# A change to a kernel

A Trainium2 kernel in raw Bass. Each change is traced through the code before it is run; then its result is given, and at the end why.

## The inputs

From the reference program:

~~~python
D_MODEL = 1024
BATCH = 1
SEQ = 256
DEPTH = 2
N_MIXERS = 4
RMS_EPS = 1e-6
D_FF = ((8 * D_MODEL // 3 + 255) // 256) * 256
DA_HEAD_DIM = 64
DA_HEADS = D_MODEL // (2 * DA_HEAD_DIM)
DA_QBLOCK = 128
RT_HEADS = 4
RT_KEY_DIM = D_MODEL // RT_HEADS
RT_VAL_DIM = 2 * RT_KEY_DIM
RT_CHUNK = 128
SG_WIDTH = 3 * D_MODEL
SG_GROUPS = 8
SG_CHUNK = 128
LRU_WIDTH = ((4 * D_MODEL // 3 + 255) // 256) * 256
LRU_BLOCK = 128
LRU_BLOCKS = LRU_WIDTH // LRU_BLOCK
CONV_WIDTH = 4
RG_C = 8.0
DEPTH_2 = 1
CHUNK = 64
N_PAST_CHUNKS = 8
BAND = (N_PAST_CHUNKS + 1) * CHUNK
ATT_HEADS = 8
ATT_HEAD_DIM = 64
ATT_WIDTH = ATT_HEADS * ATT_HEAD_DIM
MAX_REL = 256
N_REL = 2 * MAX_REL + 1
DN_HEADS = 4
DN_HEAD_DIM = 128
DN_WIDTH = DN_HEADS * DN_HEAD_DIM
CONV_K = 4
D_FF_2 = 4 * D_MODEL
EPS = 1e-6
SPLITS = [ATT_WIDTH, 2 * ATT_WIDTH, 3 * ATT_WIDTH,
          3 * ATT_WIDTH + 3 * DN_WIDTH,
          3 * ATT_WIDTH + 4 * DN_WIDTH,
          3 * ATT_WIDTH + 4 * DN_WIDTH + DN_HEADS]
def setup_inputs(seed=0):
    out = dict(first_inputs(seed))
    for name, value in second_inputs(seed + 1).items():
        if name != "x":
            out[name + "_2"] = value
    return out
def setup_inputs(seed=0):
    import zlib
    import numpy as np
    out = dict(_drawn_inputs(seed))
    spreads = {}
    factors = {'ffn1_norm': 2.981,
     'ffn2_norm': 4.856,
     'da_q_gain': 2.907,
     'da_k_gain': 2.851,
     'da_subln': 3.195,
     'rt_subln': 32.218,
     'att_q_gain_2': 3.797,
     'att_k_gain_2': 3.771,
     'att_out_gain_2': 21.867,
     'dn_out_gain_2': 32.512,
     'rel_bias_2': 7.787,
     'dn_a_log_2': 5.125,
     'ffn_norm_gain_2': 8.0}
    for name, (base, spread) in spreads.items():
        noise = np.random.default_rng([zlib.crc32(name.encode()), seed]).standard_normal(out[name].shape)
        drawn = base * np.exp(spread * noise) if base else spread * noise
        out[name] = __import__('jax').numpy.asarray(drawn.astype(out[name].dtype))
    for name, factor in factors.items():
        out[name] = (out[name] * factor).astype(out[name].dtype)
    return out
~~~

## The kernel

This version passes the check below. Parts that the changes do not touch are left out, as marked.

~~~python
from contextlib import ExitStack
import numpy as np
import concourse.bass as bass
from concourse import mybir
ALU = mybir.AluOpType
ACT = mybir.ActivationFunctionType
AX_X = mybir.AxisListType.X
F32 = mybir.dt.float32
F32R = mybir.dt.float32r
P = 128
T = 256
D = 1024
KD = D // P
EPS = 1e-6
RING = 3
# ... lines 16 to 18 left out
DA_H, DA_DH = 8, 64
LAM_INIT = 0.8 - 0.6 * float(np.exp(-0.3 * 0))
RT_H, RT_DK, RT_DV = 4, 256, 512
AT_H, AT_DH, N_REL, MAX_REL = 8, 64, 513, 256
CHUNK = 64
DN_H, DN_D, CONV_K = 4, 128, 4
FF2 = 4096
FF2C = FF2 // 512
LEVELS = 6
MASKED = -1e30
# ... lines 29 to 36 stand in the diff
    table = np.zeros((P, C_END), np.float32)
# ... lines 38 to 47 stand in the diff
    gamma = 1.0 - 2.0 ** (-5.0 - np.arange(RT_H, dtype=np.float64))
    decay = np.where(dist[:, None, :] >= 0, gamma[None, :, None] ** np.maximum(dist, 0)[:, None, :], 0.0)
    return {
        "c_table": table,
        "c_flip": np.ascontiguousarray(table[:, C_IDENT:C_IDENT + P][:, ::-1]),
# ... lines 53 to 55 left out
def first_then_second_block(nc, A, out):
    ctx = ExitStack()
    with ctx:
# ... lines 59 to 66 left out
        xg = sb("xg", [P, 2, D])
# ... lines 68 to 73 left out
        square = hid[:, :, :].rearrange("p t n -> p (t n)")
# ... lines 75 to 78 left out
        table = sb("table", [P, C_END])
        room = sb("room", [P, 2 * 6144])
# ... lines 81 to 105 left out
        da_proj, at = carve(0, 2, 3072)
        prob, at = carve(at, 2, 2, 384)
        prob1, at = carve(at, 384)
        mixed, at = carve(at, 2, 384)
        mixT, at = carve(at, 384)
        head_out, at = carve(at, 2, P)
        da_lam, at = carve(at, 4, DA_DH)
        lam_prod, at = carve(at, 2, DA_DH)
        subln, at = carve(at, P)
        rt_q, at = carve(0, 2, D)
        rt_k, at = carve(at, 2, D)
        rt_v, at = carve(at, 2, RT_H * RT_DV)
        rt_g, at = carve(at, 2, RT_H * RT_DV)
# ... lines 119 to 127 left out
        mx_dn, at = carve(0, 3, 2, 512)
        mx_gate, at = carve(at, 2, 512)
        mx_att, at = carve(at, 3, 2, 512)
        free = at
        conv_in, at = carve(at, 12, CONV_K - 1 + T)
        conv_v, at = carve(at, 4, T)
        conv_out = [qT[:, 4:8, :], kT[:, 4:8, :], conv_v]
        dn_qhT, dn_khT = qT[:, 4:8, :], kT[:, 4:8, :]
# ... lines 136 to 140 left out
        def by_pair(ap):
            return ap.rearrange("p (u n) -> p u n", u=8)
        def flat(ap):
# ... lines 144 to 162 stand in the diff
        dn_gain = gains[:, 0, 640:768]
        conv_w = sb("conv_w", [P, CONV_K * 12])
        a_log = sb("a_log", [P, DN_H])
# ... lines 166 to 171 left out
        (ab, zz, ez, uu, ln, dd, gg, beta, dec, etail, edec, bed, dn_ss, dn_rstd, att_ss, att_rs) = (
# ... lines 173 to 179 left out
        bank = [ctx.enter_context(nc.psum_tensor(f"bank{i}", [P, 512], F32)) for i in range(8)]
        ident = table[:, C_IDENT:C_IDENT + P]
# ... lines 182 to 201 left out
        dve_chain = sem("dve_chain")
# ... lines 203 to 252 left out
        mx_rows = sem("mx_rows")
        mx_diff = sem("mx_diff")
        mx_exprow = sem("mx_exprow")
        mx_masked = sem("mx_masked")
# ... lines 257 to 272 left out
        mx_gram = sem("mx_gram")
        mx_attT = sem("mx_attT")
        mx_N0 = sem("mx_N0")
        mx_N0T = sem("mx_N0T")
        mx_inv0 = sem("mx_inv0")
        mx_MT = sem("mx_MT")
        mx_Y = sem("mx_Y")
        mx_Ysb = sem("mx_Ysb")
        mx_Z = sem("mx_Z")
        mx_inv = sem("mx_inv")
        mx_val = sem("mx_val")
        mx_valsb = sem("mx_valsb")
# ... lines 285 to 319 left out
        FFN_BLOCKS = 3 * FFC
# ... lines 321 to 338 left out
            return tensor[:, 4 * (q // 2):4 * (q // 2) + 4, (q % 2) * P:(q % 2) * P + P]
        def by_four(ap):
# ... lines 341 to 352 stand in the diff
            return ap.unsqueeze(2).to_broadcast([P, ap.shape[1], P])
        def used(eng, n, turns=0):
# ... lines 355 to 357 left out
        def _(sp):
            def claim(n, turns):
                sp.wait_ge(lo_ready, n + 1 + RING * turns)
            def load_in_pair(n, w, j, c, turns=0):
                claim(n, turns)
                rows = w.rearrange("(j k p) n -> j p k n", k=4, p=P)[j]
                dst = raw[:, n % RING, :].rearrange("p (k h n) -> p k h n", k=4, h=2)
# ... lines 365 to 367 left out
            def load_in(n, w, j, col, turns=0):
                claim(n, turns)
                rows = w.rearrange("(j k p) n -> j p k n", k=4, p=P)[j]
                dst = raw[:, n % RING, :].rearrange("p (k n) -> p k n", k=4)
# ... lines 372 to 384 left out
            def load_first_half(kh):
                rows = ffn_weights[0][0].rearrange("(j k p) n -> j p k n", k=4, p=P)[0]
                dst = raw[:, 0, :].rearrange("p (k h n) -> p k h n", k=4, h=2)
# ... lines 388 to 432 left out
            def load_mix():
                w = A["w_in_2"][0].rearrange("(k p) n -> p k n", p=P)
                sp.dma_start(tail_w[:, :, :], w[:, :, 3584:3592]).then_inc(mx_small, 16)
                for dst, src in ((a_log, A["dn_a_log_2"][0]), (dt_bias, A["dn_dt_bias_2"][0])):
                    sp.dma_start(dst[:, :], src.partition_broadcast(P)).then_inc(mx_small, 16)
# ... lines 438 to 471 left out
        def _(act):
# ... lines 473 to 706 left out
            def mix():
# ... lines 708 to 720 left out
                def silu(s):
                    act.wait_ge(mx_conv, 12 * s + 12)
                    act.activation(flat(conv_out[s]), flat(conv_out[s]), ACT.Silu).then_inc(mx_silu, 1)
# ... lines 724 to 728 left out
                def squares(s):
# ... lines 730 to 732 left out
                    act.activation(flat(sq8), flat(dn_tok[s]), ACT.Square).then_inc(mx_dnsq, 1)
# ... lines 734 to 742 left out
                def turned_probabilities(h):
# ... lines 744 to 746 left out
                    act.activation(probT, bank[2][:, 0:384], ACT.Copy).then_inc(mx_PT, 1)
# ... lines 748 to 762 left out
                dst = [mx_dn[:, m, :, :] for m in range(3)] + [mx_att[:, m, :, :] for m in range(3)] + [mx_gate]
                def read(m):
                    read_chunk(n0, 18, m, dst[m], ACT.Silu if m == 6 else ACT.Copy, mx_pair[m])
                for m in range(3):
                    split(n0 + 2 * m + 2)
                    split(n0 + 2 * m + 3)
                    if m == 0:
                        act.wait_ge(mx_small, MX_SMALL)
                        act.activation(tail_hi[:, :, :], tail_w[:, :, :], ACT.Copy).then_inc(mx_tail_hi, 1)
                    read(m)
                act.wait_ge(mx_tail, 1)
                act.activation(tail_row, bank[6][0:8, 0:T], ACT.Copy).then_inc(mx_tail_sb, 1)
# ... lines 775 to 780 left out
                act.activation(conv_w[:, :], bank[7][:, 0:48], ACT.Copy).then_inc(mx_convw, 1)
# ... lines 782 to 804 left out
                act.wait_ge(mx_dec, 1)
                act.activation(edec, dec, ACT.Exp).then_inc(mx_etail, 1)
# ... lines 807 to 813 stand in the diff
                split(n0 + 13)
                tokens(0)
# ... lines 816 to 821 left out
                for c in range(2):
                    act.wait_ge(mx_aT_psum, 2 * c + 1)
                    act.activation(flat(qT[:, 2 * c:2 * c + 2, :]), bank[2 - 2 * c][:, :], ACT.Copy, scale=att_gain[:, 0:1])\
                        .then_inc(mx_aq, 1)
                for s in range(2):
                    for t in range(2):
                        act.wait_ge(mx_back_psum, 2 * s + t + 1)
                        act.activation((dn_qhT, dn_khT)[s][:, :, t * P:t * P + P], by_four(bank[4 + s * 2 + t][:, :]),
                                       ACT.Copy).then_inc(mx_back, 1)
                probabilities(0)
# ... lines 832 to 840 stand in the diff
                    probabilities(n + 1)
                act.wait_ge(mx_val, 1)
                for b in range(2):
                    act.activation(flat(quarter(dn_val, b)), bank[4 + b][:, :], ACT.Copy).then_inc(mx_valsb, 1)
# ... lines 845 to 854 left out
                act.activation(square[:, 0:512], bank[4][:, :], ACT.Square).then_inc(mx_osq, 1)
                turned_output(0, 0)
                act.wait_ge(mx_O, 4)
                act.activation(square[:, 512:1024], bank[5][:, :], ACT.Square).then_inc(mx_osq, 1)
# ... lines 859 to 864 left out
            act.dma_start(ident, A["c_table"][:, C_IDENT:C_IDENT + P]).then_inc(table_full, 16)
# ... lines 866 to 869 left out
            act.dma_start(table[:, P:], A["c_table"][:, P:]).then_inc(table_full, 16)
# ... lines 871 to 887 left out
        def _(pool):
            chain = [0]
            def link(ins):
                chain[0] += 1
                ins.then_inc(pool_chain, 1)
                pool.wait_ge(pool_chain, chain[0])
# ... lines 894 to 897 left out
            def split(n):
                pool.wait_ge(lo_ready, RING + n)
                pool.wait_ge(hi_ready, n + 1)
                pool.tensor_tensor(w_lo[:, n % RING, :], raw[:, n % RING, :], w_hi[:, n % RING, :].bitcast(F32),
                                   ALU.subtract).then_inc(lo_ready, 1)
            def da():
# ... lines 904 to 911 left out
                def q_squares(half):
                    pool.wait_ge(proj_read, 6 + 2 * (3 * half + 1))
                    if half:
                        pool.wait_ge(qk_sumsq, 4)
                    for t in range(2):
                        q = da_proj[:, t, half * 512:half * 512 + 512]
                        pool.tensor_tensor(xg[:, t, 0:512], q, q, ALU.mult).then_inc(qk_square, 1)
# ... lines 919 to 959 left out
            def mix():
# ... lines 961 to 965 left out
                pool.memset(bias[0:CHUNK, :, 0:CHUNK], MASKED).then_inc(mx_bias, 1)
                pool.wait_ge(mx_bias, 17)
                def att_squares(s):
# ... lines 969 to 976 left out
                    link(pool.tensor_scalar(att_ss[:, at], att_ss[:, at], 1.0 / AT_DH, EPS, ALU.mult, ALU.add))
# ... lines 978 to 980 left out
                for s in range(2):
                    pool.wait_ge(mx_dnss, s + 1)
                    link(pool.tensor_scalar(dn_ss[:, s, :], dn_ss[:, s, :], EPS, None, ALU.add))
                    ins = pool.tensor_tensor(dn_rstd[:, s, :], dn_ss[:, s, :], neghalf[:, 0:8], ALU.pow)
                    if s == 0:
                        link(ins)
                        ins = pool.tensor_scalar(dn_rstd[:, 0, :], dn_rstd[:, 0, :], DN_D ** -0.5, None, ALU.mult)
                    ins.then_inc(mx_dnr, 1)
                pool.wait_ge(mx_back_psum, 4)
# ... lines 990 to 1003 stand in the diff
                                           .then_inc(mx_gate_gain, 1)
                pool.wait_ge(mx_aoss, 2)
                link(pool.tensor_scalar(meansq[:, :], head_ss[:, :], 1.0 / 512, EPS, ALU.mult, ALU.add))
                pool.tensor_tensor(head_rstd[:, :], meansq[:, :], neghalf[:, 0:2], ALU.pow).then_inc(mx_aor, 1)
                pool.wait_ge(mx_oss, 2)
                link(pool.tensor_scalar(dn_ss[:, 0, :], dn_ss[:, 0, :], 1.0 / DN_D, EPS, ALU.mult, ALU.add))
                pool.tensor_tensor(dn_rstd[:, 0, :], dn_ss[:, 0, :], neghalf[:, 0:8], ALU.pow).then_inc(mx_or, 1)
            link(pool.memset(neghalf[:, :], -0.5))
# ... lines 1012 to 1020 left out
        def _(dve):
            chain = [0]
            def link(ins):
                chain[0] += 1
                ins.then_inc(dve_chain, 1)
                dve.wait_ge(dve_chain, chain[0])
            def mark(ins):
                chain[0] += 1
                ins.then_inc(dve_chain, 1)
                return chain[0]
            def split(n, turns=0):
                dve.wait_ge(hi_ready, n + 1 + RING * turns)
                dve.tensor_tensor(w_lo[:, n % RING, :], raw[:, n % RING, :], w_hi[:, n % RING, :].bitcast(F32),
                                  ALU.subtract).then_inc(lo_ready, 1)
# ... lines 1035 to 1069 left out
            def norm(g, scale=None, n=None):
                def lo(q):
                    dve.wait_ge(xt_hi_ready, 4 * g + q + 1)
                    dve.tensor_tensor(turned(xT_lo, q), by_four(bank[4 + q][:, :]), turned(xT_hi, q).bitcast(F32),
                                      ALU.subtract).then_inc(xt_lo_ready, 1)
# ... lines 1075 to 1172 left out
                def maxima(i):
                    for m in range(2):
                        dve.wait_ge(scores_ready, 2 * i + m + 1)
                        if i >= 2 and m == 0:
                            dve.wait_ge(da_exp, 4 * (i - 1))
                        for b in range(2):
                            cols = slice(0, P) if b == 0 else slice(P, 384)
                            dve.tensor_reduce(neg_max[:, i % 2, 2 * m + b:2 * m + b + 1], bank[6 + m][:, cols],
                                              AX_X, ALU.max, negate=True).then_inc(da_max, 1)
# ... lines 1182 to 1275 left out
            def mix():
# ... lines 1277 to 1279 left out
                def log_decay():
# ... lines 1281 to 1283 left out
                    dve.reciprocal(beta, beta).then_inc(mx_beta, 1)
# ... lines 1285 to 1298 left out
                def convolve(s):
                    dve.wait_ge(mx_conv_in, s + 1)
                    dve.wait_ge(mx_conv_in2, s + 1)
                    for j in range(1, CONV_K):
                        for k in range(4):
# ... lines 1304 to 1308 left out
                            dst = conv_out[s][:, k, :]
                            dve.scalar_tensor_tensor(dst, conv_in[:, c, j:j + T], conv_w[:, 12 * j + c:12 * j + c + 1],
                                                     dst, ALU.mult, ALU.add).then_inc(mx_conv, 1)
# ... lines 1312 to 1315 left out
                def att_normalise(s):
                    dve.wait_ge(qk_rnorm, 8 + s + 1)
                    for t in range(2):
                        u = 2 * s + t
                        qk = mx_att[:, s, t, :].rearrange("p (g d) -> p g d", d=AT_DH)
                        dve.tensor_tensor(qk, qk, att_rs[:, 8 * u:8 * u + 8].unsqueeze(2).to_broadcast([P, 8, AT_DH]),
                                          ALU.mult).then_inc(qk_normed, 1)
# ... lines 1323 to 1333 stand in the diff
                        cols = slice(0, P) if b == 0 else slice(P, 384)
                        dve.tensor_reduce(att_max[:, i, b:b + 1], bank[i % 2][:, cols], AX_X, ALU.max, negate=True)\
                            .then_inc(mx_max, 1)
                def att_out(g):
                    dve.wait_ge(mx_P, 8 * g + 8)
                    link(dve.reciprocal(att_recip[:, :, 4 * g:4 * g + 4], att_sum[:, :, 4 * g:4 * g + 4]))
                    dve.wait_ge(mx_AV, 4 * g + 4)
                    for t in range(2):
                        dve.tensor_tensor(att_y[:, t, g * 256:g * 256 + 256].rearrange("p (g d) -> p g d", d=AT_DH),
                                          bank[3][:, :].rearrange("p (h t d) -> p t h d", h=4, t=2)[:, t],
                                          att_recip[:, t, 4 * g:4 * g + 4].unsqueeze(2).to_broadcast([P, 4, AT_DH]),
                                          ALU.mult).then_inc(mx_ao, 1)
                def recur(n):
                    t, r = n // 2, slice(n % 2 * CHUNK, n % 2 * CHUNK + CHUNK)
                    val = flat(quarter(dn_val, t))[r, :]
                    if n == 0:
                        dve.wait_ge(mx_valsb, 4)
                        dve.tensor_copy(dn_vnew[r, :], val).then_inc(mx_vnew, 1)
                    else:
# ... lines 1353 to 1355 left out
                        dve.tensor_tensor(dn_vnew[r, :], val, bank[6][r, :], ALU.subtract).then_inc(mx_vnew, 1)
# ... lines 1357 to 1389 left out
                dve.tensor_copy(dec, bank[6][:, 16:24]).then_inc(mx_dec, 1)
# ... lines 1391 to 1393 left out
                split(n0 + 12)
                dve.wait_ge(mx_dec, 1)
# ... lines 1396 to 1404 stand in the diff
                link(dve.tensor_tensor(bed, beta, edec, ALU.mult))
                att_sum_squares(2)
                att_sum_squares(3)
                dve.wait_ge(table_full, 32)
                dve.wait_ge(mx_exprow, 3)
# ... lines 1410 to 1418 stand in the diff
                for t in range(2):
                    dve.wait_ge(mx_tok_psum, 4 + t + 1)
                    dve.tensor_tensor(quarter(dn_vbeta, t), by_four(bank[4 + t][:, :]), wide(beta[:, 4 * t:4 * t + 4]), ALU.mult)\
# ... lines 1422 to 1427 left out
                for c in range(2):
                    dve.wait_ge(mx_aT_psum, 2 * c + 2)
                    dve.tensor_scalar(flat(kT[:, 2 * c:2 * c + 2, :]), bank[3 - 2 * c][:, :], att_gain[:, 1:2], None,
# ... lines 1431 to 1480 stand in the diff
                recur(1)
                att_out(1)
                recur(2)
                dve.wait_ge(mx_aor, 1)
# ... lines 1485 to 1489 left out
                def turned_output(p, b):
                    for t in range(2):
                        dve.wait_ge(yT_hi, 8 + 2 * p + t + 1)
                        at = (slice(None), slice(4 * p, 4 * p + 4), slice(t * P, t * P + P))
                        dve.tensor_tensor(xT_lo[at], by_four(bank[b + t][:, :]), xT_hi[at].bitcast(F32), ALU.subtract)\
# ... lines 1495 to 1527 left out
        def _(pe):
# ... lines 1529 to 1534 left out
            def turn(g, q):
                pe.wait_ge(xg_ready, 4 * g + q + 1)
                for k in range(4):
                    at = (q // 2) * 512 + k * P
                    tr = pe.transpose(bank[4 + q][:, k * P:k * P + P], xg[:, q % 2, at:at + P], ident)
                tr.then_inc(xt_psum, 1)
            def in_block(n, j, banks, turns=0, norm=None, done=None):
# ... lines 1542 to 1546 left out
                for t in range(2):
# ... lines 1548 to 1557 left out
                    if j == 1 and t == 0:
                        mm.then_inc(done, 1)
                mm.then_inc(wt_used, 1)
# ... lines 1561 to 1792 left out
            def rt():
                n0, n1 = first["rt_in"], first["rt_out"]
                project(n0, 6, 4, 6)
                for m in range(6, 12):
                    h = m - 8
                    pe.wait_ge(proj_read, 6 + 2 * (6 + (m - 1 if m >= 8 else 3 + m - 5)))
                    for j in range(2):
                        in_block(n0 + 2 * m + j, j, 2 * rt_pair[m], done=proj_done)
                        if h < 0:
                            c = 2 * (m - 6) + j
                            for s, src in enumerate((rt_q, rt_k)):
                                if c:
                                    pe.wait_ge((qT_ready, kT_ready)[s], 4 + c)
                                for k in range(2):
                                    for t in range(2):
                                        at = (2 * c + k) * P
                                        tr = pe.transpose(bank[6 + s][:, k * T + t * P:k * T + t * P + P],
                                                          src[:, t, at:at + P], ident)
                                tr.then_inc(qk_turned, 1)
                        elif j == 0:
# ... lines 1813 to 1817 left out
                            for cols, keys, queries in ((slice(0, T), slice(0, P), slice(0, T)),
                                                        (slice(T, 384), slice(P, T), slice(P, T))):
                                for k in range(2):
                                    mm = pe.matmul(bank[6][:, cols], kT[:, 2 * h + k, keys], qT[:, 2 * h + k, queries],
                                                   start=k == 0, stop=k == 1)
                            mm.then_inc(scores_ready, 1)
# ... lines 1824 to 1833 left out
                def turn_y(h):
# ... lines 1835 to 1837 left out
                    for t in range(2):
                        for k in range(4):
                            at = h * 512 + k * P
                            tr = pe.transpose(bank[6 + t][:, k * P:k * P + P], rt_g[:, t, at:at + P], ident)
                        tr.then_inc(yT_psum, 1)
# ... lines 1843 to 1852 left out
            def mix():
                n0, n1 = first["mix_in"], first["mix_out"]
                def tail():
                    pe.wait_ge(mx_tail_lo, 1)
                    for k in range(KD):
                        mm = split_product(bank[6][0:8, 0:T], tail_hi[:, k, :], tail_lo[:, k, :], xT_hi[:, k, :],
                                           xT_lo[:, k, :], k == 0, k == KD - 1)
                    mm.then_inc(mx_tail, 1)
                    pe.wait_ge(mx_small, MX_SMALL)
                    pe.transpose(bank[7][:, 0:48], conv_row, ident[0:48, 0:48]).then_inc(mx_convw_psum, 1)
                def turn_conv(c):
                    for k in range(2):
                        for t in range(2):
                            at = (c % 2 * 2 + k) * P
                            tr = pe.transpose(bank[2 + c % 4][:, k * T + t * P:k * T + t * P + P],
                                              mx_dn[:, c // 2, t, at:at + P], ident)
                    tr.then_inc(mx_conv_psum, 1)
                def rows(src, b):
                    for u in range(8):
# ... lines 1872 to 1877 stand in the diff
                        for h in range(4):
                            tr = pe.transpose(bank[4 + s % 2 * 2 + t][:, h * P:h * P + P],
                                              conv_out[s][:, h, t * P:t * P + P], ident)
                        tr.then_inc(mx_tok_psum, 1)
                def turn_att(c):
                    for s in range(2):
                        for k in range(2):
                            for t in range(2):
                                at = (2 * c + k) * P
                                tr = pe.transpose(bank[2 - 2 * c + s][:, k * T + t * P:k * T + t * P + P],
                                                  mx_att[:, s, t, at:at + P], ident)
                        tr.then_inc(mx_aT_psum, 1)
                def pair_scores(p):
                    if p:
                        pe.wait_ge(mx_P, 4 * p)
                    rows = [slice(m * AT_DH, (m + 1) * AT_DH) for m in range(2)]
# ... lines 1894 to 1901 left out
                def values(h):
# ... lines 1903 to 1905 left out
                    for b in range(3):
                        tr = pe.transpose(bank[2][:, b * P:b * P + P], prob_a[:, h % 2, b * P:b * P + P], ident)
                    tr.then_inc(mx_PT_psum, 1)
                def values_2(h):
                    pe.wait_ge(mx_PT, h + 1)
                    if h == 4:
                        pe.wait_ge(mx_ao, 2)
                    v = mx_att[:, 2, :, h * AT_DH:h * AT_DH + AT_DH]
                    o = [bank[3][:, h % 4 * P + t * AT_DH:h % 4 * P + (t + 1) * AT_DH] for t in range(2)]
                    pe.matmul(o[0], probT[:, 0:P], v[:, 0, :], start=True, stop=True)
                    pe.matmul(o[1], probT[:, P:T], v[:, 0, :], start=True, stop=False)
                    pe.matmul(o[1], probT[:, T:384], v[:, 1, :], start=False, stop=True).then_inc(mx_AV, 1)
                def recur(n):
                    t, r = n // 2, slice(n % 2 * CHUNK, n % 2 * CHUNK + CHUNK)
                    if n:
                        pe.wait_ge(mx_state, 4 * (n - 1) + 1)
                        for h in range(4):
                            mm = pe.matmul(bank[6][r, h * P:h * P + P], dn_kcT[:, 4 * t + h, r],
                                           dn_state[(n - 1) % 2][:, h * P:h * P + P], start=True, stop=True)
                        mm.then_inc(mx_KS, 1)
                    else:
                        pe.wait_ge(mx_valsb, 4)
                        pe.wait_ge(mx_qd, 1)
                    pe.wait_ge(mx_vnew, n + 1)
                    if n < 3:
                        for h in range(4):
                            mm = pe.matmul(bank[7][:, h * P:h * P + P], dn_ktail[r, 4 * t + h, :],
                                           dn_vnew[r, h * P:h * P + P], start=True, stop=True)
                        mm.then_inc(mx_SU, 1)
                    tok = slice(t * P + n % 2 * CHUNK, t * P + n % 2 * CHUNK + CHUNK)
                    if n:
                        for h in range(4):
                            at = slice(h * P, h * P + P)
                            pe.matmul(bank[4 + t][r, at], dn_qhT[:, h, tok], dn_state[(n - 1) % 2][:, at],
# ... lines 1940 to 1946 stand in the diff
                    for t in range(2):
                        for k in range(4):
                            tr = pe.transpose(bank[b + t][:, k * P:k * P + P], src[:, t, k * P:k * P + P], ident)
                        tr.then_inc(yT_psum, 1)
                for m in range(7):
                    for j in range(2):
# ... lines 1953 to 1956 left out
                        elif m == 3:
                            pe.wait_ge(proj_read, 6 + 2 * (18 + 3))
                            pe.wait_ge(mx_tail_sb, 1)
                            for t in range(2):
                                tr = pe.transpose(bank[6][:, t * 8:t * 8 + 8], tail_row[:, t * P:t * P + P], ident[0:8, 0:8])
                            tr.then_inc(mx_tail, 1)
# ... lines 1963 to 1969 left out
                        elif m == 4:
                            pe.wait_ge(mx_g, 1)
                            pe.wait_ge(table_full, 32)
                            pe.matmul(bank[6][:, 16:24], cum, gg, start=True, stop=True).then_inc(mx_cum, 1)
                        elif m == 5 and j == 0:
                            pe.wait_ge(mx_dec, 1)
                            pe.matmul(bank[6][:, 24:32], last_row, dec, start=True, stop=True).then_inc(mx_last, 1)
# ... lines 1977 to 1983 stand in the diff
                        elif m == 6 and j == 0:
                            pe.wait_ge(mx_last_diff, 1)
                            pe.wait_ge(mx_convw, 1)
                            to_tokens(1)
                        elif m == 6:
                            pe.wait_ge(mx_tok, 2)
# ... lines 1990 to 1996 stand in the diff
                pe.wait_ge(mx_tok, 4)
                pe.wait_ge(mx_vbeta, 2)
                for s in range(2):
                    pe.wait_ge(mx_dnn, s + 1)
                    for t in range(2):
                        for h in range(4):
                            tr = pe.transpose(bank[4 + s * 2 + t][:, h * P:h * P + P], dn_tok[s][:, 4 * t + h, :], ident)
                        tr.then_inc(mx_back_psum, 1)
                pe.wait_ge(mx_bias, 17)
                pe.wait_ge(mx_aq, 2)
# ... lines 2007 to 2057 stand in the diff
                recur(0)
                values_2(6)
                values(7)
                recur(1)
                values_2(7)
# ... lines 2063 to 2112 left out
~~~

## The check

Each version is built for the chip and then run in the instruction-level simulator with its race detector on. The run must end, and the outputs must be finite and agree with the reference within bounds. A version can fail by a data race, a semaphore race, a deadlock, NaN or inf, wrong values, a read of memory that it has not written, or a refusal by the build. The simulator fills memory that was never written with NaN and refuses most reads of bytes that still belong to an earlier tile.

## Change 1, to the kernel above

~~~diff
--- before.py
+++ after.py
@@ -29,8 +29,10 @@
 C_IDENT = 0
 C_CUM = C_IDENT + P
 C_LAST = C_CUM + P
-C_LEVEL = C_LAST + P
-C_END = C_LEVEL + LEVELS * P
+C_OWN_IDENT = C_LAST + P
+C_OWN_CUM = C_OWN_IDENT + CHUNK
+C_LEVEL = C_OWN_CUM + CHUNK
+C_END = C_LEVEL + LEVELS * CHUNK
 def constants():
     j = np.arange(P)[:, None]
     i = np.arange(P)[None, :]
@@ -38,10 +40,13 @@
     table[:, C_IDENT:C_IDENT + P] = i == j
     table[:, C_CUM:C_CUM + P] = (j <= i) & (j // CHUNK == i // CHUNK)
     table[:, C_LAST:C_LAST + P] = j == (i // CHUNK) * CHUNK + CHUNK - 1
+    jc, ic = j % CHUNK, i[:, :CHUNK]
+    table[:, C_OWN_IDENT:C_OWN_IDENT + CHUNK] = ic == jc
+    table[:, C_OWN_CUM:C_OWN_CUM + CHUNK] = jc <= ic
     for n in range(LEVELS):
         half = 1 << n
-        table[:, C_LEVEL + n * P:C_LEVEL + (n + 1) * P] = (
-            (j // (2 * half) == i // (2 * half)) & (j // half % 2 == 0) & (i // half % 2 == 1))
+        table[:, C_LEVEL + n * CHUNK:C_LEVEL + (n + 1) * CHUNK] = (
+            (jc // (2 * half) == ic // (2 * half)) & (jc // half % 2 == 0) & (ic // half % 2 == 1))
     dist = np.arange(T)[None, :] - j
     slopes = 2.0 ** (-8.0 * np.arange(1, DA_H + 1) / DA_H)
     alibi = np.where(dist[:, None, :] >= 0, -slopes[None, :, None] * dist[:, None, :], MASKED)
@@ -144,19 +149,20 @@
             return ap.rearrange("p a b -> p (a b)")
         dn_tok = [by_pair(room[:, s * 1024:s * 1024 + 1024]) for s in range(3)]
         dn_kbe, dn_ktail, dn_vbeta = dn_tok
-        dn_AT = by_pair(room[:, free:free + 1024])
-        dn_attT = by_pair(room[:, free + 1024:free + 2048])
-        dn_X = by_pair(room[:, free + 2048:free + 3072])
-        dn_XT = by_pair(flat(conv_v))
-        dn_LT = by_pair(xg[:, 0, :])
+        dn_AT = by_pair(room[:, free:free + 512])
+        dn_attT = by_pair(room[:, free + 1024:free + 1536])
+        dn_X = by_pair(room[:, free + 2048:free + 2560])
+        dn_XT = by_pair(flat(conv_v)[:, 0:512])
+        dn_LT = by_pair(xg[:, 0, 0:512])
         dn_exprow = by_pair(xg[:, 1, :])
-        dn_Y = by_pair(flat(dn_khT))
-        dn_val = dn_AT
-        dn_kcT = dn_X
+        dn_Y = by_pair(flat(dn_khT)[:, 0:512])
+        dn_val = by_pair(room[:, free:free + 1024])
+        dn_kcT = by_pair(room[:, free + 2048:free + 3072])
         dn_state, dn_vnew = [xg[:, 0, 0:512], flat(kT[:, 4:6, :])], xg[:, 0, 512:1024]
         dn_y = room[:, 0:1024].rearrange("p (t n) -> p t n", t=2)
         sq8 = by_pair(square)
-        dn_MT = sq8
+        dn_MT = [by_pair(square[:, 0:512]), by_pair(square[:, 512:1024])]
+        halves = [slice(0, CHUNK), slice(CHUNK, P)]
         att_y = mx_att[:, 0, :, :]
         out_gain = gains[:, 0, 0:512]
         conv_row = gains[0:CONV_K * 12, 0, 512:640]
@@ -341,12 +347,12 @@
             return ap.rearrange("p (k n) -> p k n", k=4)
         last_out = [first[a] + b - 1 for a, b in PHASES
                     if a not in ("da_in", "rt_in", "mix_in")]
-        level = [table[:, C_LEVEL + n * P:C_LEVEL + n * P + P].unsqueeze(1).to_broadcast([P, 8, P])
+        level = [table[:, C_LEVEL + n * CHUNK:C_LEVEL + n * CHUNK + CHUNK].unsqueeze(1).to_broadcast([P, 8, CHUNK])
                  for n in range(LEVELS)]
         cum = table[:, C_CUM:C_CUM + P]
         last_row = table[:, C_LAST:C_LAST + P]
-        sum_mask = cum.unsqueeze(1).to_broadcast([P, 8, P])
-        two_idents = ident.unsqueeze(1).to_broadcast([P, 4, P])
+        sum_mask = table[:, C_OWN_CUM:C_OWN_CUM + CHUNK].unsqueeze(1).to_broadcast([P, 8, CHUNK])
+        own_idents = table[:, C_OWN_IDENT:C_OWN_IDENT + CHUNK].unsqueeze(1).to_broadcast([P, 8, CHUNK])
         def quarter(ap, b):
             return ap[:, 4 * b:4 * b + 4, :]
         def wide(ap):
@@ -807,7 +813,7 @@
                 act.wait_ge(mx_last_diff, 1)
                 act.activation(etail, etail, ACT.Exp).then_inc(mx_etail, 1)
                 act.wait_ge(mx_rows, 1)
-                act.wait_ge(mx_diff, 8)
+                act.wait_ge(mx_diff, 1)
                 for b in range(2):
                     act.activation(flat(quarter(dn_exprow, b)), bank[4 + b][:, :], ACT.Exp).then_inc(mx_exprow, 1)
                 act.activation(flat(dn_LT), flat(dn_LT), ACT.Exp).then_inc(mx_exprow, 1)
@@ -832,9 +838,8 @@
                 turned_probabilities(0)
                 probabilities(1)
                 for n in range(1, LEVELS):
-                    for b in range(2):
-                        act.wait_ge(mx_Y, 2 * (n - 1) + b + 1)
-                        act.activation(flat(quarter(dn_Y, b)), bank[4 + b][:, :], ACT.Copy).then_inc(mx_Ysb, 1)
+                    act.wait_ge(mx_Y, n)
+                    act.activation(flat(dn_Y), bank[4][:, :], ACT.Copy).then_inc(mx_Ysb, 1)
                     if n <= 3:
                         split(n1 + n - 1)
                     turned_probabilities(n)
@@ -990,14 +995,14 @@
                 pool.tensor_tensor(dn_kbe, dn_tok[1], wide(bed), ALU.mult).then_inc(mx_ktail, 1)
                 pool.wait_ge(mx_ktail, 1)
                 pool.tensor_tensor(dn_ktail, dn_tok[1], wide(etail), ALU.mult).then_inc(mx_ktail, 1)
-                pool.wait_ge(mx_MT, 4)
+                pool.wait_ge(mx_MT, 2)
                 pool.tensor_tensor(dn_qhT[:, :, 0:P], dn_qhT[:, :, 0:P], quarter(dn_exprow, 0), ALU.mult)\
                     .then_inc(mx_ktail, 1)
-                pool.wait_ge(mx_MT, 6)
+                pool.wait_ge(mx_MT, 3)
                 pool.tensor_tensor(dn_qhT[:, :, P:T], dn_qhT[:, :, P:T], quarter(dn_exprow, 1), ALU.mult)\
                     .then_inc(mx_qd, 1)
                 pool.wait_ge(proj_read, 6 + 2 * 25)
-                pool.wait_ge(mx_MT, 8)
+                pool.wait_ge(mx_MT, 4)
                 for t in range(2):
                     pool.tensor_tensor(by_four(mx_gate[:, t, :]), by_four(mx_gate[:, t, :]),
                                        dn_gain[:, :].unsqueeze(1).to_broadcast([P, 4, P]), ALU.mult)\
@@ -1323,11 +1328,10 @@
                 def sum_squares(s):
                     dve.wait_ge(mx_dnsq, s + 1)
                     dve.tensor_reduce(dn_ss[:, s, :], sq8, AX_X, ALU.add).then_inc(mx_dnss, 1)
-                def level_mask(n, b):
-                    if n > 1:
-                        dve.wait_ge(mx_Y, 2 * (n - 2) + b + 1)
-                    dve.tensor_tensor(quarter(dn_MT, b), quarter(dn_AT, b), level[n][:, 4 * b:4 * b + 4, :], ALU.mult)\
-                        .then_inc(mx_MT, 1)
+                def level_mask(n):
+                    if n > 2:
+                        dve.wait_ge(mx_Y, n - 2)
+                    dve.tensor_tensor(dn_MT[n % 2], dn_AT, level[n], ALU.mult).then_inc(mx_MT, 1)
                 def maxima(i):
                     dve.wait_ge(mx_S, i + 1)
                     for b in range(2):
@@ -1396,9 +1400,13 @@
                 dve.wait_ge(mx_last, 1)
                 dve.tensor_tensor(etail, bank[6][:, 24:32], dec, ALU.subtract).then_inc(mx_last_diff, 1)
                 dve.wait_ge(mx_rows, 1)
-                for u in range(8):
-                    dve.tensor_scalar(dn_LT[:, u, :], bank[4 + u // 4][:, u % 4 * P:u % 4 * P + P], dec[:, u:u + 1], 0.0,
-                                      ALU.subtract, ALU.min).then_inc(mx_diff, 1)
+                for b in range(2):
+                    for r in halves:
+                        last = dve.tensor_tensor(quarter(dn_LT, b)[r], by_four(bank[4 + b][:, :])[r, :, r],
+                                                 dec[r, 4 * b:4 * b + 4].unsqueeze(2).to_broadcast([CHUNK, 4, CHUNK]),
+                                                 ALU.subtract)
+                link(last)
+                dve.tensor_scalar(flat(dn_LT), flat(dn_LT), 0.0, None, ALU.min).then_inc(mx_diff, 1)
                 convolve(2)
                 split(n0 + 13)
                 dve.wait_ge(mx_etail, 2)
@@ -1410,9 +1418,7 @@
                 link(dve.tensor_tensor(dn_LT, dn_LT, sum_mask, ALU.mult))
                 dve.wait_ge(mx_rows, 2)
                 dve.wait_ge(mx_conv, 36)
-                for b in range(2):
-                    dve.tensor_tensor(flat(quarter(dn_AT, b)), flat(quarter(dn_LT, b)), bank[2 + b][:, :], ALU.mult)\
-                        .then_inc(mx_masked, 1)
+                dve.tensor_tensor(flat(dn_AT), flat(dn_LT), bank[2][:, :], ALU.mult).then_inc(mx_masked, 1)
                 sum_squares(0)
                 att_normalise(0)
                 att_normalise(1)
@@ -1431,50 +1437,34 @@
                                       ALU.mult).then_inc(mx_ak, 1)
                 maxima(0)
                 maxima(1)
-                dve.wait_ge(mx_masked, 2)
-                gram = []
-                for b in range(2):
-                    dve.wait_ge(mx_gram, b + 1)
-                    gram.append(mark(dve.tensor_tensor(flat(quarter(dn_AT, b)), flat(quarter(dn_AT, b)), bank[4 + b][:, :],
-                                                       ALU.mult)))
-                for b in range(2):
-                    dve.wait_ge(dve_chain, gram[b])
-                    dve.tensor_tensor(quarter(dn_X, b), quarter(dn_AT, b), level[0][:, 4 * b:4 * b + 4, :], ALU.mult)\
-                        .then_inc(mx_N0, 1)
-                first_XT = []
-                for b in range(2):
-                    dve.wait_ge(mx_N0, b + 1)
-                    first_XT.append(mark(dve.tensor_tensor(quarter(dn_XT, b), two_idents, quarter(dn_X, b), ALU.subtract)))
-                for b in range(2):
-                    dve.wait_ge(mx_N0T, b + 1)
-                    dve.wait_ge(dve_chain, first_XT[b])
-                    dve.tensor_tensor(quarter(dn_X, b), two_idents, by_four(bank[4 + b][:, :]), ALU.subtract)\
-                        .then_inc(mx_inv0, 1)
-                    level_mask(1, b)
-                for b in range(2):
-                    dve.wait_ge(mx_gram, 3 + b)
-                    dve.tensor_tensor(flat(quarter(dn_attT, b)), flat(quarter(dn_LT, b)), bank[6 + b][:, :], ALU.mult)\
-                        .then_inc(mx_attT, 1)
+                dve.wait_ge(mx_masked, 1)
+                dve.wait_ge(mx_gram, 1)
+                link(dve.tensor_tensor(flat(dn_AT), flat(dn_AT), bank[4][:, :], ALU.mult))
+                dve.tensor_tensor(dn_X, dn_AT, level[0], ALU.mult).then_inc(mx_N0, 1)
+                dve.wait_ge(mx_N0, 1)
+                link(dve.tensor_tensor(dn_XT, own_idents, dn_X, ALU.subtract))
+                dve.wait_ge(mx_N0T, 1)
+                dve.tensor_tensor(dn_X, own_idents, by_pair(bank[5][:, :]), ALU.subtract).then_inc(mx_inv0, 1)
+                level_mask(1)
+                dve.wait_ge(mx_gram, 2)
+                dve.tensor_tensor(flat(dn_attT), flat(dn_LT), bank[7][:, :], ALU.mult).then_inc(mx_attT, 1)
                 for n in range(1, LEVELS):
                     if n + 1 < LEVELS:
-                        for b in range(2):
-                            level_mask(n + 1, b)
+                        level_mask(n + 1)
                     if n == 4:
                         att_out(0)
                     elif n > 1:
                         split(n1 + min(n - 2, 2))
-                    for b in range(2):
-                        dve.wait_ge(mx_Z, 2 * (n - 1) + b + 1)
-                        if n > 1:
-                            dve.wait_ge(mx_inv, 4 * (n - 2) + 2 * b + 2)
-                        for dst, src in ((dn_X, bank[4 + b]), (dn_XT, bank[6 + b]))[n // (LEVELS - 1):]:
-                            dve.tensor_tensor(flat(quarter(dst, b)), flat(quarter(dst, b)), src[:, :], ALU.subtract)\
-                                .then_inc(mx_inv, 1)
-                        if b == 0:
-                            maxima(n + 1)
+                    for z, (dst, src) in enumerate(((dn_X, bank[5]), (dn_XT, bank[6]))):
+                        if z or n + 1 < LEVELS:
+                            dve.wait_ge(mx_Z, min(2 * n - 1 + z, 2 * LEVELS - 3))
+                            if n > 1:
+                                dve.wait_ge(mx_inv, 2 * n - 3 + z)
+                            dve.tensor_tensor(flat(dst), flat(dst), src[:, :], ALU.subtract).then_inc(mx_inv, 1)
+                    maxima(n + 1)
                 maxima(7)
                 dve.wait_ge(mx_val, 1)
-                dve.wait_ge(mx_inv, 4 * (LEVELS - 2) + 2)
+                dve.wait_ge(mx_inv, 2 * LEVELS - 3)
                 for b in range(2):
                     dve.tensor_copy(flat(quarter(dn_kcT, b)), bank[6 + b][:, :]).then_inc(mx_valsb, 1)
                 recur(0)
@@ -1872,6 +1862,18 @@
                         mm = pe.matmul(bank[b + u // 4][:, u % 4 * P:u % 4 * P + P],
                                        src[:, u:u + 1].to_broadcast([P, P]), ident, start=True, stop=True)
                     mm.then_inc(mx_rows, 1)
+                def own_rows(src, b):
+                    for u in range(8):
+                        for r in halves:
+                            mm = pe.matmul(bank[b][r, u * CHUNK:u * CHUNK + CHUNK], src[:, u:u + 1].to_broadcast([P, CHUNK]),
+                                           ident[:, r], start=True, stop=True)
+                    mm.then_inc(mx_rows, 1)
+                def by_chunk(dst, lhsT, rhs):
+                    for u in range(8):
+                        for r in halves:
+                            mm = pe.matmul(dst[r, u * CHUNK:u * CHUNK + CHUNK], lhsT[r, u, :], rhs[r, u, :],
+                                           start=True, stop=True)
+                    return mm
                 def to_tokens(s):
                     pe.wait_ge(mx_silu, s + 1)
                     for t in range(2):
@@ -1940,7 +1942,7 @@
                                       start=h == 0, stop=False)
                     for h in range(4):
                         at = slice(h * P, h * P + P)
-                        mm = pe.matmul(bank[4 + t][r, at], dn_attT[r, 4 * t + h, r], dn_vnew[r, at],
+                        mm = pe.matmul(bank[4 + t][r, at], dn_attT[r, 4 * t + h, :], dn_vnew[r, at],
                                        start=n == 0, stop=n == 0 or h == 3)
                     mm.then_inc(mx_O, 1)
                 def turn_output(p, src, b):
@@ -1977,7 +1979,7 @@
                             pe.wait_ge(mx_conv_in, 3)
                             pe.wait_ge(mx_conv_in2, 3)
                             rows(dec, 4)
-                            rows(beta, 2)
+                            own_rows(beta, 2)
                         elif m == 5:
                             pe.wait_ge(mx_exprow, 2)
                             to_tokens(0)
@@ -1990,7 +1992,7 @@
                             to_tokens(2)
                         in_block(n0 + 2 * m + j, j, mx_pair[m] * 2, norm=6 if m == 0 else None, done=proj_done)
                 pe.wait_ge(qk_normed, 12)
-                pe.wait_ge(mx_masked, 2)
+                pe.wait_ge(mx_masked, 1)
                 turn_att(0)
                 pe.wait_ge(proj_read, 6 + 2 * 25)
                 turn_att(1)
@@ -2007,51 +2009,47 @@
                 pe.wait_ge(mx_ak, 2)
                 pair_scores(0)
                 pe.wait_ge(mx_back, 4)
-                for b, rhs in ((4, dn_khT), (6, dn_qhT)):
+                for b, rhs in ((4, dn_khT), (7, dn_qhT)):
                     for u in range(8):
-                        tok = slice(u // 4 * P, u // 4 * P + P)
-                        mm = pe.matmul(bank[b + u // 4][:, u % 4 * P:u % 4 * P + P], dn_khT[:, u % 4, tok],
-                                       rhs[:, u % 4, tok], start=True, stop=True)
-                        if u % 4 == 3:
-                            mm.then_inc(mx_gram, 1)
-                for b in range(2):
-                    pe.wait_ge(mx_N0, b + 1)
-                    for u in range(4):
-                        tr = pe.transpose(bank[4 + b][:, u * P:u * P + P], dn_X[:, 4 * b + u, :], ident)
-                    tr.then_inc(mx_N0T, 1)
+                        for r in halves:
+                            tok = slice(u // 4 * P + r.start, u // 4 * P + r.stop)
+                            mm = pe.matmul(bank[b][r, u * CHUNK:u * CHUNK + CHUNK], dn_khT[:, u % 4, tok],
+                                           rhs[:, u % 4, tok], start=True, stop=True)
+                    mm.then_inc(mx_gram, 1)
+                pe.wait_ge(mx_N0, 1)
+                for u in range(8):
+                    for r in halves:
+                        mm = pe.matmul(bank[5][r, u * CHUNK:u * CHUNK + CHUNK], dn_X[r, u, :], ident[r, r],
+                                       start=True, stop=True)
+                mm.then_inc(mx_N0T, 1)
                 values(0)
                 for n in range(1, LEVELS):
-                    for b in range(2):
-                        pe.wait_ge(mx_MT, 2 * (n - 1) + b + 1)
-                        if n == 1:
-                            pe.wait_ge(mx_inv0, b + 1)
-                        else:
-                            pe.wait_ge(mx_inv, 4 * (n - 2) + 2 * b + 2)
-                        for u in range(4 * b, 4 * b + 4):
-                            mm = pe.matmul(bank[4 + b][:, u % 4 * P:u % 4 * P + P], dn_MT[:, u, :], dn_X[:, u, :],
-                                           start=True, stop=True)
-                        mm.then_inc(mx_Y, 1)
-                        if b == 0:
-                            values_2(n - 1)
+                    pe.wait_ge(mx_MT, n)
+                    if n == 1:
+                        pe.wait_ge(mx_inv0, 1)
+                    else:
+                        pe.wait_ge(mx_inv, 2 * n - 3)
+                    by_chunk(bank[4], dn_MT[n % 2], dn_X).then_inc(mx_Y, 1)
+                    values_2(n - 1)
                     if n % 2:
                         pair_scores((n + 1) // 2)
-                    for b in range(2):
-                        pe.wait_ge(mx_Ysb, 2 * (n - 1) + b + 1)
-                        if n == 1:
-                            pe.wait_ge(mx_attT, b + 1)
-                        for u in range(4 * b, 4 * b + 4):
-                            at = slice(u % 4 * P, u % 4 * P + P)
-                            if n < LEVELS - 1:
-                                pe.matmul(bank[4 + b][:, at], dn_XT[:, u, :], dn_Y[:, u, :], start=True, stop=True)
-                            mm = pe.matmul(bank[6 + b][:, at], dn_Y[:, u, :], dn_XT[:, u, :], start=True, stop=True)
-                        mm.then_inc(mx_Z, 1)
+                    pe.wait_ge(mx_Ysb, n)
+                    if n > 1:
+                        pe.wait_ge(mx_inv, 2 * n - 2)
+                    if n + 1 < LEVELS:
+                        by_chunk(bank[5], dn_XT, dn_Y).then_inc(mx_Z, 1)
+                    by_chunk(bank[6], dn_Y, dn_XT).then_inc(mx_Z, 1)
                     values(n)
-                pe.wait_ge(mx_inv, 4 * (LEVELS - 2) + 2)
+                pe.wait_ge(mx_inv, 2 * LEVELS - 3)
                 pe.wait_ge(mx_ktail, 2)
+                pe.wait_ge(mx_attT, 1)
                 for u in range(8):
                     at = slice(u % 4 * P, u % 4 * P + P)
-                    pe.matmul(bank[4 + u // 4][:, at], dn_XT[:, u, :], dn_vbeta[:, u, :], start=True, stop=True)
-                    mm = pe.matmul(bank[6 + u // 4][:, at], dn_kbe[:, u, :], dn_XT[:, u, :], start=True, stop=True)
+                    for r in halves:
+                        pe.matmul(bank[4 + u // 4][r, at], dn_XT[r, u, :], dn_vbeta[r, u, :], start=True, stop=True)
+                    for r in halves:
+                        mm = pe.matmul(bank[6 + u // 4][:, u % 4 * P + r.start:u % 4 * P + r.stop], dn_kbe[r, u, :],
+                                       dn_XT[r, u, :], start=True, stop=True)
                 mm.then_inc(mx_val, 1)
                 values_2(5)
                 values(6)
~~~

### Trace

1. Hunks in order.
 - Constants: level masks shrink to 64 columns; C_OWN_IDENT and C_OWN_CUM are new.
 - Views: AT, attT, X, XT, LT, Y become [128, 8, 64]; val and kcT keep 1024 columns; MT becomes two 512-column buffers; `halves` is new.
 - Masks: `sum_mask` and `own_idents` become 64 wide.
 - ACT: `mx_diff` wait 8 to 1; one Y copy per level from bank 4.
 - Pool: `mx_MT` waits 4, 6, 8 become 2, 3, 4.
 - DVE: level_mask, LT difference, masked AT, inverse loop rewritten over banks 2, 4, 5, 6, 7.
 - PE: own_rows, by_chunk, grams, N0T, Y/Z loop, final val products; attT indexed by `:`.

2. Table. C_END = 384 + 64 + 64 + 6*64 = 896, below the former 1152. `jc` is [128,1] and `ic` is [1,64], so each mask broadcasts to [128,64]. The largest level has 2*half = 64, so no old level mask crossed a chunk and nothing is lost. The load `table[:, P:]` covers the new columns; DVE waits `table_full` 32 before `sum_mask`, and `own_idents` is read later.

3. LT. `rows(dec, 4)` leaves dec[column] in banks 4 and 5. For b=1, r=64:128 the input is [64,4,64] at columns 64..127 of each pair, and the output and dec broadcast are also [64,4,64] on those partitions. Only the last of four is linked. Does that cover the first three? The Trainium skill's PSUM page calls the VectorE queue strict FIFO, and an engine-attached update fires on completion; the linked fourth therefore stands after the others. The min then raises `mx_diff` to 1. ACT waits 1 before reading banks 4 and 5, and PE waits `mx_exprow` 2 before overwriting them.

4. Beta rows. For u=7 the output is bank 2 columns 448..511, on partitions 0..63 then 64..127, with M=64, K=128, N=64. The value is beta[r.start+c], as the masked product needs. `mx_rows` reaches 2. DVE multiplies once and raises `mx_masked` to 1; PE waits 1 before turn_att. AT lies in conv_in, and `dve.wait_ge(mx_conv, 36)` precedes its write.

5. Grams. PE waits `mx_back` 4, so ACT has drained banks 4..7. Bank 4 takes kk^T and bank 7 qk^T, each half over its own chunk tokens. DVE waits `mx_gram` 1, links AT, and makes X. PE waits `mx_N0` 1 and computes X^T into bank 5 with `ident[r, r]`, a true 64x64 identity for both halves. XT is linked before X is overwritten; the overwrite waits `mx_N0T` 1. XT lies in conv_v, whose reader to_tokens(2) precedes the gram on PE, so `mx_gram` orders it.

6. Does Pool still scale dn_qhT only after the q gram? MT count 1 comes before DVE's `mx_gram` 2 wait; count 2 is level_mask(2), after it. Pool waits 2. Closed, and 3 and 4 are reached by levels 3 and 4.

7. Level loop, n=1. PE waits MT 1 and inv0 1, writes Y to bank 4 from MT[1] and X; ACT copies it, Ysb=1. PE writes bank 5 (Z=1) and bank 6 (Z=2). XT is covered by inv0, issued after its link. DVE waits Z 1, updates X (inv 1); waits Z 2, updates XT (inv 2), so both XT readers are done. At n=2 PE waits inv 1 for X, Ysb 2, inv 2 before rereading XT and overwriting banks 5 and 6.

8. n=3: level_mask(4) writes MT[0] after Y 2, its last reader; PE needs MT 3, made at n=2, and inv 3. Level_mask(3) waited Y 1 for MT[1]. n=5: no level_mask; PE waits MT 5, inv 7, Ysb 5, inv 8, and writes bank 6 only: Z = 8+1 = 9. DVE skips z=0; z=1 waits min(10, 9)=9 and inv 8, giving inv 9. The closing waits are 2*6-3 = 9. Dn_Y is rewritten by ACT only after Y n, which follows the previous Z on PE.

9. Deadlock with attention? At n=1 maxima(2) needs pair_scores(1), issued before PE's Ysb wait; its P 4 appears to be fed by heads 0 and 1, ahead of ACT's loop. At n=4 att_out(0) needs AV 4; values_2(3) follows Y 4, which needs MT 4 and inv 5, both from DVE's n=3. At n=5 pair_scores(3) needs heads through 5, and ACT issues probabilities(5) at n=4 after DVE's maxima(5). No cycle in the printed lines; the bodies of probabilities are left out.

10. Final products. Bank 4 was last read at Ysb 5, bank 5 at inv 7, bank 6 at inv 9, and bank 7 by attT, for which PE waits `mx_attT` 1. Dn_val covers AT, last read by level_mask(5) before inv 9. Its end, free+1024, is where attT starts. kcT overlaps X. Recur reads `dn_attT[r, 4*t+h, :]`, the same chunk block as before, with K=64 and M=64. Pool's kbe is covered by `mx_ktail` 2.

11. Row tiles. `by_chunk` alternates K=64 row halves in one bank, but outputs lie on partitions 0..63 and 64..127, different quadrants. The kbe products differ: `dn_kbe[0:64]` then `dn_kbe[64:128]`, back to back, both write all 128 partitions of bank 6 (u=0: columns 0..63, then 64..127). The Trainium skill's PSUM page says two TensorE writes from different row tiles of one tiling mode into one bank and quadrant collide on silicon. Nothing separates them here. Bytes are disjoint and both are on one queue, whose matmuls complete in program order per the TensorE page. A byte-based race check would see no conflict; a check of row-tile concurrency would. This stays open.

12. Accumulate bits: each new matmul has start and stop True and nothing spans two matmuls, so clearing neighbours' bits loses no data. The new DVE operands have at most one PSUM input, and LT's SBUF input and output share a start quadrant.

13. Space falls with the table; every view lies inside its former buffer.

14. Weighing: counts, shapes and values close throughout. The riskiest new access to the shared bytes is the XT/bank 6 update, closed by `dve.wait_ge(mx_Z, min(2 * n - 1 + z, 2 * LEVELS - 3))` and PE's `pe.wait_ge(mx_inv, 2 * n - 2)`. The one remaining exposure is the kbe row-tile pair of step 11, a bank conflict if the check models it. The forecast is a pass, with B as the main alternative.

Verdict before the run: it passes the check (chance of passing: 77 in 100).

### Result

The version failed with a data race.

~~~text
PsumBankConflict: PSUM bank conflict (core 0): PE WRITE(bank6) and the earlier PE WRITE(bank6) both use PSUM bank 6, partitions 0-31, and nothing orders them: the earlier instruction is PE instruction #5693 and engine PE is only synchronized with PE instructions through #5687. PSUM collision: two Tensor Engine matmuls from different row tiles (stationary operands at SBUF partitions 0 and 64, tiling mode 64x128) write the same PSUM bank quadrant (partitions 0-127 and 0-127) without ordering. The PE array runs different row tiles of one tiling mode concurrently; on trn2 this is NRT error 1004 (PSUM_COLLISION) at 4 or more fp32 columns per matmul and silently wrong sums at 1-2 columns.
Prior Instruction I-7598 :  PE Matmult out=[dt.float32@bank6_set:[[512, 128], [1, 64]]] in=[dt.float32@room_set+10276:[[12288, 64], [1, 64]], dt.float32@room_set:[[12288, 64], [1, 128]]] start_tensor_calc=True stop_tensor_calc=True tile_size=(64, 128) tile_position=(0, 0) 
Current Instruction I-7599 :  PE Matmult out=[dt.float32@bank6_set+64:[[512, 128], [1, 64]]] in=[dt.float32@room_set+796708:[[12288, 64], [1, 64]], dt.float32@room_set+786432:[[12288, 64], [1, 128]]] start_tensor_calc=True stop_tensor_calc=True tile_size=(64, 128) tile_position=(64, 0) 
~~~

## Trying a fix

Step 11 found this fault. I-7598 and I-7599 are the kbe products of u=0: columns 0 and 64 of bank6, row tiles 0 and 64, all 128 partitions. Each row tile needs its own bank, 6 or 7, and the kcT copies must follow that layout.

~~~diff
--- before.py
+++ after.py
@@ -1467,5 +1467,5 @@
                 dve.wait_ge(mx_inv, 2 * LEVELS - 3)
                 for b in range(2):
-                    dve.tensor_copy(flat(quarter(dn_kcT, b)), bank[6 + b][:, :]).then_inc(mx_valsb, 1)
+                    dve.tensor_copy(dn_kcT[:, :, halves[b]], by_pair(bank[6 + b][:, :])).then_inc(mx_valsb, 1)
                 recur(0)
                 recur(1)
@@ -2049,5 +2049,5 @@
                         pe.matmul(bank[4 + u // 4][r, at], dn_XT[r, u, :], dn_vbeta[r, u, :], start=True, stop=True)
                     for r in halves:
-                        mm = pe.matmul(bank[6 + u // 4][:, u % 4 * P + r.start:u % 4 * P + r.stop], dn_kbe[r, u, :],
+                        mm = pe.matmul(bank[6 + r.start // CHUNK][:, u * CHUNK:u * CHUNK + CHUNK], dn_kbe[r, u, :],
                                        dn_XT[r, u, :], start=True, stop=True)
                 mm.then_inc(mx_val, 1)
~~~

Bank 6 now takes only row tile 0 and bank 7 only row tile 64, 8*64 = 512 columns each. Earlier writes there are closed by `mx_inv` 9 and `mx_attT` 1, later ones by `mx_valsb` 4. Each copy puts 64 columns per pair into its half of kcT, so layout and counts stay. The vbeta products use separate quadrants. The remaining risks are the strided copy and a fault hidden later in the run; a pass is likely. Chance of passing: 88 in 100.

The patched version passed the check.

The run confirms that separate banks for the kbe row tiles cure the conflict; the patched version was not run on a chip. The patch adds no wait and keeps the change whole; the kcT copies become strided. The forecast's "Bank 6 now takes only row tile 0" holds for the kbe products alone: `by_chunk(bank[6], dn_Y, dn_XT)` writes bank 6 from both row tiles. Separate banks are one cure: the rule would also allow one bank if a semaphore wait ordered each half's writes after the other's. In the other new products that are printed, no two row tiles of one tiling mode write one bank and quadrant.

## Why change 1 failed

The rule is in the message and on the Trainium skill's PSUM page: TensorE writes from different row tiles of one tiling mode must not meet unordered in one bank and quadrant, even at disjoint columns. The old kernel's `dn_kbe[:, u, :]` contracts all 128 partitions at once, so it had no two row tiles here. A chip would be harmed: at this width, page and message give a PSUM collision error.

The trace in hindsight. Step 11 had the pair and the rule, then left it open: "A byte-based race check would see no conflict; a check of row-tile concurrency would." It set matmuls completing in program order against the rule, although the PSUM page leaves the ordering of different row tiles to software. M=128 for `dn_kbe[r, u, :]`, the shared bank and the missing wait were all in the printed lines, and the two matmuls are adjacent, so the conflict was settled before the run.

Step 14 then ranked the `mx_Z` and `mx_inv` exchange as the riskiest access and called a pass, treating a certain conflict as a mere exposure. Its phrase "counts, shapes and values close throughout" covers semaphores and values but not the bank. The recounts in steps 2, 7 and 8 hold.

To carry over. When a K=128 matmul is split into two K=64 row halves, list the bank and output quadrants of each half. Writes from different row tiles of one tiling mode that share a bank and quadrant with no ordering between them can collide even at disjoint columns, and queue order does not excuse them.
